# A change to a kernel

A Trainium2 kernel in raw Bass. Each change is traced through the code before it is run; then its result is given, and at the end why.

## The inputs

From the reference program:

~~~python
D_MODEL = 1024
BATCH = 1
SEQ = 256
DEPTH = 2
N_EVEN = (DEPTH + 1) // 2
N_ODD = DEPTH // 2
HEAD_DIM = 64
CONV_W = 3
A_W = D_MODEL // 2
B_W = D_MODEL - A_W
POOL_WINDOWS = (2, 4, 8, 16)
N_POOL = len(POOL_WINDOWS)
POOL_G = B_W // N_POOL
EV_IN_W = 3 * A_W + B_W
MIX_W = A_W + B_W
H_FOX = D_MODEL // (2 * HEAD_DIM)
H_MOBA = D_MODEL // (2 * HEAD_DIM)
H_ATT = H_FOX + H_MOBA
ATT_W = H_ATT * HEAD_DIM
OD_IN_W = 3 * ATT_W + H_FOX
ATTN_SCALE = HEAD_DIM ** -0.5
FOX_Q_BLOCK = 128
MOBA_BLOCK = 256
MOBA_TOPK = 3
MOBA_Q_CHUNK = 32
T5_BUCKETS = 32
T5_MAX_DIST = 128
FORGET_BIAS_INIT = 2.0
D_FF = 2816
RMS_EPS = 1e-6
DEPTH_2 = 1
N_SB_HEADS = 8
N_DIFF_HEADS = 4
N_DIFF_MAPS = 2 * N_DIFF_HEADS
SB_WIDTH = N_SB_HEADS * HEAD_DIM
DIFF_V_DIM = 2 * HEAD_DIM
DIFF_WIDTH = N_DIFF_HEADS * DIFF_V_DIM
DIFF_QK_WIDTH = N_DIFF_MAPS * HEAD_DIM
MIX_WIDTH = SB_WIDTH + DIFF_WIDTH
IN_PROJ_WIDTH = 3 * SB_WIDTH + 2 * DIFF_QK_WIDTH + DIFF_WIDTH
CONV_WIDTH = 3
PLE_DIM = 256
def setup_inputs(seed=0):
    out = dict(first_inputs(seed))
    for name, value in second_inputs(seed + 1).items():
        if name != "x":
            out[name + "_2"] = value
    return out
def setup_inputs(seed=0):
    import zlib
    import numpy as np
    out = dict(_drawn_inputs(seed))
    spreads = {}
    factors = {'ffn_conv_b': 5.917,
     'lambda_q1_2': 6.802,
     'lambda_k1_2': 5.757,
     'lambda_q2_2': 171.904,
     'g_subln_2': 2.678,
     'conv_b_2': 4.535,
     'g_ple_2': 24.791,
     'lambda_k2_2': 64.0}
    for name, (base, spread) in spreads.items():
        noise = np.random.default_rng([zlib.crc32(name.encode()), seed]).standard_normal(out[name].shape)
        drawn = base * np.exp(spread * noise) if base else spread * noise
        out[name] = jnp.asarray(drawn.astype(out[name].dtype))
    for name, factor in factors.items():
        out[name] = (out[name] * factor).astype(out[name].dtype)
    return out
~~~

## The kernel

This version passes the check below. Parts that the changes do not touch are left out, as marked.

~~~python
import math
from contextlib import ExitStack
import concourse.bass as bass
import numpy as np
from concourse import mybir
P = 128
SEQ = 256
D = 1024
DC = D // P
FF = 2816
FC = FF // P
HALF = FC // 2
HD = 64
HEADS = 8
PAIRS = 8
PLE = 256 // P
RING = 4
SLOT = HALF * P
SPAN = 3 * P
TAPS = 3
EPS = 1e-6
# ... lines 22 to 28 left out
PHASES = [("even_in", 4, DC), ("even_out", 2, DC), ("up0", 11, DC), ("down0", 4, HALF),
# ... lines 30 to 33 left out
VECTORS = [("mix0", DC), ("ffn0", DC), ("mix1", DC), ("ffn1", DC), ("attn2", DC), ("ffn2", DC),
# ... lines 35 to 37 left out
MID = 4
# ... lines 39 to 42 left out
def build_program(nc, streams, x_in, p_in, vectors_in, pool_in, gate_in, rel_in, onehot_in, count_in, out):
    f32, f32r = mybir.dt.float32, mybir.dt.float32r
    ALU, ACT, AX = mybir.AluOpType, mybir.ActivationFunctionType, mybir.AxisListType
    ds = bass.ds
    base, total = {}, 0
    for name, quads, _ in PHASES:
        base[name] = total
        total += quads
    follow = {PHASES[n][0]: PHASES[n + 1] for n in range(len(PHASES) - 1)}
    quads_of = {name: quads for name, quads, _ in PHASES}
    tiles_of = {name: tiles for name, _, tiles in PHASES}
    ys_base, n = {}, 0
    for name, chunks in (("even_in", 8), ("up0", FC), ("att0", PAIRS), ("up1", FC), ("att1", PAIRS), ("up2", FC)):
        ys_base[name] = n
# ... lines 57 to 72 left out
    with ExitStack() as ctx:
        def sb(name, shape, dt=f32):
            return ctx.enter_context(nc.sbuf_tensor(name, shape, dt))
        def sem(name):
            return ctx.enter_context(nc.semaphore(name))
        h = sb("h", [P, DC, SEQ])
        xs = sb("xs", [P, DC, 2, SEQ], f32r)
        ys = sb("ys", [P, FC, 2, SEQ], f32r)
# ... lines 81 to 84 left out
        qkv = sb("qkv", [P, 3 * DC, SEQ])
        bias = sb("bias", [P, HEADS + 1, SEQ])
        work = sb("work", [P, 5, 2 * SPAN])
        rstd = sb("rstd", [P, SEQ])
        acc = sb("acc", [P, SEQ])
        mid_acc = sb("mid_acc", [P, SEQ])
        mid_rstd = sb("mid_rstd", [P, SEQ])
        vec = sb("vec", [P, VECTOR_COLUMNS])
        gate_w = sb("gate_w", [P, DC, HEADS])
        ident = sb("ident", [P, P])
# ... lines 95 to 101 stand in the diff
        neg_fcum = sb("neg_fcum", [P, SEQ])
        row_max = sb("row_max", [P, 2, 4])
        row_sum = sb("row_sum", [P, 2, 4])
        row_inv = sb("row_inv", [P, 2, 4])
        row_forget = sb("row_forget", [P, 2, HEADS])
        lam = sb("lam", [P, 8])
        eps = sb("eps", [P, 1])
# ... lines 109 to 115 left out
        def slot(n, a, b):
            return work[:, n, a:b]
        def two(n, width):
            return work[:, n, 0:2 * width].rearrange("p (c t) -> p c t", c=2)
        def halves(n):
            return work[:, n, :].rearrange("p (c t) -> p c t", c=2)
# ... lines 122 to 128 stand in the diff
        even_c, even_a, even_b = slot(2, 0, SEQ), slot(2, 256, 512), slot(2, 512, 768)
        even_y, even_p = slot(3, 0, SEQ), slot(3, 256, 512)
        up_u, up_g = two(0, TAPS - 1 + SEQ), two(1, TAPS - 1 + SEQ)
        up_a, up_s, up_v = two(2, SEQ), two(3, SEQ), two(4, SEQ)
        gate_z, gate_l = work[0:HEADS, 3, 0:SEQ], work[0:HEADS, 3, 256:512]
        ple_z, ple_s, ple_t = halves(0), halves(1), halves(2)
        scores_sb = [halves(0), halves(1)]
# ... lines 136 to 150 stand in the diff
        vectors_landed = sem("vectors_landed")
        consts_landed = sem("consts_landed")
        hi_ready = sem("hi_ready")
        lo_ready = [sem(f"lo_ready{s}") for s in range(RING)]
        units_done = sem("units_done")
        bank_read = sem("bank_read")
# ... lines 157 to 160 left out
        stat_ready = sem("stat_ready")
        root_ready = sem("root_ready")
        mid_mean = sem("mid_mean")
        mid_root = sem("mid_root")
        yh_ready = sem("yh_ready")
        ys_ready = sem("ys_ready")
# ... lines 167 to 170 left out
        dve_step = sem("dve_step")
        act_step = sem("act_step")
        pooled_in = sem("pooled_in")
        pooled = sem("pooled")
        even_ready = sem("even_ready")
# ... lines 176 to 181 stand in the diff
        table_out = sem("table_out")
        toeplitz_out = sem("toeplitz_out")
        bias_landed = sem("bias_landed")
# ... lines 185 to 188 left out
        fgate_in = sem("fgate_in")
        fgate_log = sem("fgate_log")
        f_sums = sem("f_sums")
        f_turned = sem("f_turned")
        f_ready = sem("f_ready")
# ... lines 194 to 202 left out
        soft_done = sem("soft_done")
# ... lines 204 to 208 left out
        diff_y = sem("diff_y")
# ... lines 210 to 218 left out
        def each_quad(engine, first, end, body, steps=None, per_quad=0):
            if end - first < 2:
                for i in range(first, end):
                    body(i)
                return
            begun = steps.n if steps else 0
            with engine.Fori(first, end) as i:
                if steps:
                    steps.base, steps.n = (i - first) * per_quad + begun, 0
                body(i)
                if steps:
                    assert steps.n == per_quad, steps.n
            if steps:
                steps.base, steps.n = 0, begun + per_quad * (end - first)
# ... lines 233 to 235 left out
            def mark(self, instruction):
                self.n += 1
                instruction.then_inc(self.semaphore, 1)
                return self.base + self.n
            def wait(self, value):
                self.engine.wait_ge(self.semaphore, value)
            def __call__(self, instruction):
                self.wait(self.mark(instruction))
        block = ctx.enter_context(nc.Block())
# ... lines 245 to 269 left out
        def _(pool):
            steps = Steps(pool, pool_step)
            def split_phase(name, first, end):
                tiles = tiles_of[name]
                def split_quad(i):
                    q = i + base[name]
                    for s in POOL_SLOTS[name]:
                        pool.wait_ge(hi_ready, q * RING + s + 1)
                        nc.gpsimd.tensor_tensor(wl[:, s, 0:tiles * P], raw[:, s, 0:tiles * P],
                                                wh[:, s, 0:tiles * P].bitcast(f32), ALU.subtract).then_inc(lo_ready[s], 1)
                each_quad(pool, first, end, split_quad)
            def pick(out_ap, compare, fill, at, pattern, per_row):
                return nc.gpsimd.affine_select(out=out_ap, in_=out_ap, compare_op=compare, fill=fill, base=at, pattern=pattern,
# ... lines 283 to 289 stand in the diff
            steps(nc.gpsimd.memset(sel[:, :, :], 0.0))
# ... lines 291 to 297 stand in the diff
            split_phase("even_in", 3, 4)
            pick(sel[:, :, :], ALU.not_equal, HD ** 0.5, -HD, [[-1, HEADS], [0, P]], 1).then_inc(masks_ready, 1)
            for name, quads, _ in PHASES[1:]:
                split_phase(name, 0, quads)
        @block.scalar
        def _(act):
# ... lines 304 to 309 left out
            def round_ahead(name, i, s):
                target, q = ahead(name, i, s)
                if target:
                    round_unit(q, s, tiles_of[target])
            def phase(name, body):
                last = quads_of[name] - 1
                each_quad(act, 0, last, lambda i: body(i))
                body(last)
            def wait_square(n, m):
                act.wait_ge(square_used, m + (DC * n - 1))
            def square_chunk(m, parity):
                nc.scalar.activation(square[:, parity:parity + 1, :], h[:, ds(m, 1), :], ACT.Square).then_inc(square_ready, 1)
            def norm_chunk(n, m, parity):
                wait_square(n, m)
                nc.scalar.activation(xs[:, ds(m, 1), 0, :], h[:, ds(m, 1), :], ACT.Identity,
                                     scale=column(VECTORS[n][0], m)).then_inc(xh_ready, 1)
                if n == MID:
                    nc.scalar.activation(mid_square[:, parity:parity + 1, :], h[:, ds(m, 1), :], ACT.Square, scale=column("mid", m))
                square_chunk(m, parity)
# ... lines 329 to 338 stand in the diff
                for m in (2 * n, 2 * n + 1):
                    nc.scalar.activation(xs[:, m, 0, :], h[:, m, :], ACT.Identity, scale=column("mix0", m)).then_inc(xh_ready, 1)
                if n == 0:
# ... lines 342 to 355 left out
            def round_ys(chunk, source, scale=1.0, func=ACT.Copy):
                nc.scalar.activation(ys[:, chunk, 0, :], source, func, scale=scale).then_inc(yh_ready, 1)
# ... lines 358 to 369 left out
            def residual_out(name, n):
                def body(i):
                    for s in range(RING):
                        round_ahead(name, i, s)
                        act.wait_ge(bank_read, (i + base[name]) * RING + s + 1)
                        norm_chunk(n, i * RING + s, s % 2)
                phase(name, body)
            def residual_down(name, n):
                def body(i):
                    for s in range(RING):
                        round_ahead(name, i, s)
                        if s >= 2:
                            act.wait_ge(bank_read, (i + base[name]) * RING + 2 * (s - 1))
                            norm_chunk(n, i * 2 + (s - 2), s - 2)
# ... lines 384 to 409 stand in the diff
                    N = PAIRS * layer + n
                    act.wait_ge(relu_done, stick_before(N) + 1)
                    steps(nc.scalar.activation(stick_l, score_banks[:, :, 0:SPAN], ACT.Abs, scale=HD ** -0.5))
                    steps(nc.scalar.activation(stick_l, stick_l, ACT.Exp, scale=-1.0))
                    nc.scalar.activation(stick_l, stick_l, ACT.Ln, bias=1.0).then_inc(log1p_done, 1)
                def softmax_exp(n):
                    N = PAIRS * layer + n
                    act.wait_ge(logits_done, soft_before(N) + 1)
                    e = scores_sb[n % 2]
                    for half in range(2):
                        for b, (a, z) in enumerate(((0, P), (P, SPAN))):
                            at = 2 * b + half
                            last = nc.scalar.activation(e[:, half, a:z], e[:, half, a:z], ACT.Exp,
                                                        bias=row_max[:, n % 2, at:at + 1],
                                                        accum_out=row_sum[:, n % 2, at:at + 1])
                    last.then_inc(exp_done, 1)
                def copy_turned(n):
# ... lines 427 to 436 left out
                    nc.scalar.activation(qkv[:, 3 * n + 2, :].rearrange("p (b d) -> p b d", b=2), turned_banks[:, :, SPAN:SPAN + P],
                                         ACT.Copy).then_inc(turned_read, 1)
                def round_out(n):
                    N = PAIRS * layer + n
                    act.wait_ge(pv_done, N + 1)
# ... lines 442 to 450 stand in the diff
                    steps(nc.scalar.activation(diff_r, diff_x, ACT.Ln))
                    nc.scalar.activation(diff_r, diff_r, ACT.Exp, scale=-0.5).then_inc(diff_guess, 1)
                def is_diff(n):
# ... lines 454 to 473 stand in the diff
            def load_bias(layer):
                act.dma_start(bias[:, 0:HEADS, :], toeplitz_dram[layer * HEADS:(layer + 1) * HEADS].rearrange("h p k -> p h k"))\
                   .then_inc(bias_landed, 16)
# ... lines 477 to 481 left out
            up("up0", 0, ACT.Silu, FC, False)
            act.wait_ge(toeplitz_out, 16)
            load_bias(0)
            act.dma_start(bias[:, HEADS, :], toeplitz_dram[2 * HEADS]).then_inc(bias_landed, 16)
# ... lines 486 to 495 stand in the diff
            load_bias(1)
            up("up1", 1, ACT.Silu, FC, False)
# ... lines 498 to 518 left out
        def _(dve):
# ... lines 520 to 524 left out
            def split_ahead(name, i, s):
                target, q = ahead(name, i, s)
                if target and s not in POOL_SLOTS[target]:
                    split_unit(q, s, tiles_of[target])
            def phase(name, body, per_quad=0):
                last = quads_of[name] - 1
                each_quad(dve, 0, last, lambda i: body(i), steps, per_quad)
                body(last)
            def norm_low(n, m):
                dve.wait_ge(xh_ready, m + (DC * n + 1))
                nc.vector.scalar_tensor_tensor(xs[:, ds(m, 1), 1, :], h[:, ds(m, 1), :], column(VECTORS[n][0], m),
                                               xs[:, ds(m, 1), 0, :].bitcast(f32), ALU.mult, ALU.subtract).then_inc(xl_ready, 1)
            def add_square(n, m, parity):
                dve.wait_ge(square_ready, m + (DC * n + 1))
                dve.wait_ge(square_used, m + DC * n)
                if n == MID:
# ... lines 541 to 556 stand in the diff
            def low_ys(chunk, source, name, count):
                dve.wait_ge(yh_ready, count + (ys_base[name] + 1))
                nc.vector.tensor_tensor(ys[:, chunk, 1, :], source, ys[:, chunk, 0, :].bitcast(f32), ALU.subtract)\
                  .then_inc(ys_ready, 1)
            def tap(out_ap, padded, taps, chunk, chunks, k):
                return nc.vector.scalar_tensor_tensor(out_ap, padded[:, k:k + SEQ], column(taps, chunk + k * chunks), out_ap,
                                                      ALU.mult, ALU.add)
# ... lines 564 to 630 left out
                def body(i):
                    q = i + base[name]
                    for s in range(RING):
                        m = i * RING + s
                        dve.wait_ge(units_done, q * RING + s + 1)
                        nc.vector.tensor_tensor(h[:, ds(m, 1), :], h[:, ds(m, 1), :], proj[:, s:s + 1, 0:SEQ], ALU.add)\
                          .then_inc(bank_read, 1)
                        if s % 2:
                            split_ahead(name, i, s)
                        dve.wait_ge(bank_read, q * RING + s + 1)
                        norm_low(n, m)
                        add_square(n, m, s % 2)
                phase(name, body)
            def residual_down(name, n):
                clear_acc()
                def body(i):
                    q = i + base[name]
                    split_ahead(name, i, 1)
                    for c in range(2):
                        m = i * 2 + c
                        dve.wait_ge(units_done, q * RING + 3 + c)
                        nc.vector.tensor_tensor(h[:, ds(m, 1), :], h[:, ds(m, 1), :], proj[:, c:c + 1, 0:SEQ], ALU.add)\
                          .then_inc(bank_read, 2)
                        if c:
                            split_ahead(name, i, 3)
                        dve.wait_ge(bank_read, q * RING + 2 * c + 2)
                        norm_low(n, m)
                        add_square(n, m, c)
                phase(name, body)
            def up(name, layer, chunks, both):
# ... lines 661 to 705 stand in the diff
                    kind, c = order[n]
                    dve.wait_ge(s_done, N + 1)
# ... lines 708 to 717 left out
                    first = steps.mark(nc.vector.scalar_tensor_tensor(e[:, :, 0:P], S[:, :, 0:P], HD ** -0.5, b[:, :, P:SEQ],
# ... lines 719 to 732 left out
                def normalise(n):
# ... lines 734 to 749 left out
                    for b, (a, z) in enumerate(spans):
                        last = nc.vector.tensor_scalar(e[:, 1, a:z], e[:, 1, a:z], inv[:, 2 * b + 1:2 * b + 2], None, ALU.mult)
                    steps(last)
                    for b, (a, z) in enumerate(spans):
                        last = nc.vector.scalar_tensor_tensor(e[:, 0, a:z], e[:, 0, a:z], inv[:, 2 * b:2 * b + 1], e[:, 1, a:z],
                                                              ALU.mult, ALU.add)
                    last.then_inc(norm_done, 1)
                def relu(n):
# ... lines 758 to 761 left out
                    nc.vector.tensor_scalar(scores_sb[n % 2], score_banks[:, :, 0:SPAN], 0.0, None, ALU.max).then_inc(relu_done, 1)
                def softplus(n):
# ... lines 764 to 773 stand in the diff
                def diff_scale(n):
                    dve.wait_ge(diff_guess, n + 1)
# ... lines 776 to 818 stand in the diff
                if layer == 1:
                    steps.wait(normed)
            residual_out("even_out", 1)
            norm_scale(1)
            up("up0", 0, FC, False)
# ... lines 824 to 857 left out
        def _(pe):
# ... lines 859 to 873 left out
            ALL, LAST = range(DC), DC - 1
# ... lines 875 to 908 left out
            def down_phase(name, ys_name):
                def quad(i):
                    q = i + base[name]
                    for s in range(RING):
                        b, c = divmod(s, 2)
                        first = isinstance(i, int) and i == 0 and c == 0
                        ready = (lambda t: pe.wait_ge(ys_ready, ys_base[ys_name] + b * HALF + t + 1)) if first else None
                        unit(q, s, slot_bank(c), lambda t: from_ys(b * HALF + t), range(HALF), start=b == 0, stop=b == 1,
                             ready=ready, read=q * RING - 2 + 2 * c).then_inc(units_done, 1)
                quad(0)
                each_quad(pe, 1, quads_of[name], quad)
# ... lines 920 to 930 stand in the diff
                    N = PAIRS * layer + n
                    kind, c = order[n]
                    pe.wait_ge(bank_read, q0 * RING + 3 * n + 2)
                    if n >= 1:
                        if order[n - 1][0] == "stick":
# ... lines 936 to 938 left out
                    if kind == "fox":
                        pe.wait_ge(f_ready, 1)
                    for half in range(2):
                        rows = slice(HD * half, HD * half + HD)
                        bank = score_banks[:, half, :]
# ... lines 944 to 951 stand in the diff
                                                skip_group_check=True)
                        if kind == "fox":
                            pick = sel[rows, 2 * c + half, :]
                            nc.tensor.matmul(bank[:, 0:P], pick, neg_fcum[rows, 0:P], start=False, stop=False, skip_group_check=True)
                            last = nc.tensor.matmul(bank[:, P:SPAN], pick, neg_fcum[rows, :], start=False, stop=True,
                                                    skip_group_check=True)
# ... lines 958 to 968 stand in the diff
                    if order[n][0] == "stick":
                        pe.wait_ge(soft_done, stick_before(N) + 1)
                        for half in range(2):
# ... lines 972 to 982 stand in the diff
                        for half in range(1 if order[n][0] == "diff" else 2):
                            for b in range(3):
                                last = nc.tensor.transpose(turned_banks[:, half, b * P:(b + 1) * P], e[:, half, b * P:(b + 1) * P],
                                                           ident[:, :])
                    last.then_inc(t_done, 1)
                def weigh(n):
                    N = PAIRS * layer + n
# ... lines 990 to 995 stand in the diff
                        pe.wait_ge(ys_ready, ys_base[f"att{layer}"] + n)
                    if kind == "stick":
# ... lines 998 to 1000 left out
                    for half in range(1 if kind == "diff" else 2):
                        a, z = (0, P) if kind == "diff" else (HD * half, HD * half + HD)
                        bank = out_bank[a:z, :]
                        nc.tensor.matmul(bank, values(n, 0, a, z), w[:, half, 0:SEQ], start=True, stop=False)
                        last = nc.tensor.matmul(bank[:, P:SEQ], values(n, 1, a, z), w[:, half, SEQ:SPAN], start=False, stop=True)
                    last.then_inc(pv_done, 1)
                def diff_squares(n):
                    pe.wait_ge(diff_copied, n + 1)
                    nc.tensor.matmul(diff_stat, ones[:, :], diff_sq, start=True, stop=True).then_inc(diff_sum, 1)
# ... lines 1010 to 1034 stand in the diff
                    turn(j - 1)
                out_q = base[out_name]
                def out_unit(s, tiles, **flags):
                    ready = (lambda t: pe.wait_ge(ys_ready, ys_base[f"att{layer}"] + t + 1)) if s == 0 else None
                    return unit(out_q, s, slot_bank(s), from_ys, tiles, ready=ready, read=out_q * RING, **flags)
# ... lines 1040 to 1114 left out
def weight_units(w, order, split=1):
# ... lines 1116 to 1141 left out
    for layer, (w_up, w_down) in enumerate(((a["ffn_w_in"][0], a["ffn_w_out"][0]), (a["ffn_w_in"][1], a["ffn_w_out"][1]),
                                            (a["w_up_2"][0], a["w_down_2"][0]))):
# ... lines 1144 to 1186 left out
~~~

## The check

Each version is built for the chip and then run in the instruction-level simulator with its race detector on. The run must end, and the outputs must be finite and agree with the reference within bounds. A version can fail by a data race, a semaphore race, a deadlock, NaN or inf, wrong values, a read of memory that it has not written, or a refusal by the build. The simulator fills memory that was never written with NaN and refuses most reads of bytes that still belong to an earlier tile. The race detector takes semaphore waits and drains, with what follows from them, as order. Queue order serves between TensorE's matmuls and transposes, except in the row-tile case below; on another engine it does not order a compute instruction's write after an earlier compute instruction's read, whatever the distance. It also counts as data races, when nothing orders them, two engines on one PSUM bank and 32-partition quadrant, reads included; two matmuls from different row tiles of one tiling mode into one bank and quadrant; and two Pool instructions in which different Q7 cores both read or both write the same 16 partitions, the cores being counted from each operand's start partition. A wait on an engine's compute instruction covers its earlier compute instructions. Most reads of SBUF or PSUM bytes last written under another tensor's name are refused, padding included.

## Change 1, to the kernel above

~~~diff
--- before.py
+++ after.py
@@ -95,7 +95,6 @@
         ones = sb("ones", [P, P])
         neg_tri = sb("neg_tri", [P, P])
         neg_ones = sb("neg_ones", [P, P])
-        past = sb("past", [P, P])
         not_past = sb("not_past", [P, P])
         sel = sb("sel", [P, HEADS, P])
         fcum = sb("fcum", [P, SEQ])
@@ -122,7 +121,8 @@
         square = two(4, SEQ)
         root = slot(4, 512, 768)
         mid_square = two(3, SEQ)
-        mid_rstd_square = slot(3, 512, 768)
+        mid_sum = slot(3, 512, 768)
+        mid_rms = bias[:, HEADS, :]
         PAD = 16
         pool_u, pool_a, pool_b = slot(0, 0, PAD + SEQ), slot(0, 272, 272 + PAD + SEQ), slot(1, 0, PAD + SEQ)
         even_cv = slot(1, 272, 272 + TAPS - 1 + SEQ)
@@ -136,15 +136,19 @@
         probs_t = [halves(2), halves(3)]
         stick_l = halves(4)
         free = sel[:, :, :].rearrange("p a b -> p (a b)")
-        diff_o, diff_sq, diff_x, diff_r = (free[:, n * SEQ:(n + 1) * SEQ] for n in range(4))
+        diff_first, diff_sq, diff_x, diff_r = (free[:, n * SEQ:(n + 1) * SEQ] for n in range(4))
         diff_t = bias[:, HEADS, :]
+        diff_o = [diff_first, fcum[:, :]]
         first_squares = work[:, 0:3, :].rearrange("p a b -> p (a b)")[:, 0:DC * SEQ].rearrange("p (c t) -> p c t", c=DC)
         psum = ctx.enter_context(nc.psum_tensor("psum", [P, 8, 512], f32))
         proj, aux = psum[:, 0:RING, :], psum[:, RING:2 * RING, :]
         QKV_BANKS = 3
         score_banks, turned_banks = psum[:, 3:5, :], psum[:, 5:7, :]
         out_bank, diff_stat = psum[:, 7, 0:SEQ], psum[:, 7, SEQ:2 * SEQ]
-        gate_bank, forget_bank = psum[0:HEADS, 6, 0:SEQ], psum[:, 6, SEQ:SEQ + 2 * HEADS]
+        gate_bank, forget_bank = psum[0:HEADS, 7, SEQ:2 * SEQ], psum[:, 7, SEQ:SEQ + 2 * HEADS]
+        EARLY = QKV_BANKS
+        def qkv_bank(u):
+            return turned_banks[:, 0, 0:SEQ] if u == EARLY else psum[:, u % QKV_BANKS, 0:SEQ]
         stat, mid_stat = psum[:, 7, 0:SEQ], psum[:, 7, SEQ:2 * SEQ]
         raw_landed = [sem(f"raw_landed{s}") for s in range(RING)]
         x_landed = [sem(f"x_landed{n}") for n in range(4)]
@@ -176,6 +180,7 @@
         conv_begun = sem("conv_begun")
         conv_ready = sem("conv_ready")
         gated = sem("gated")
+        value_ready = sem("value_ready")
         inner_ready = sem("inner_ready")
         table_sum = sem("table_sum")
         table_ready = sem("table_ready")
@@ -283,7 +288,6 @@
                                                channel_multiplier=per_row)
             split_phase("even_in", 0, 1)
             nc.gpsimd.memset(neg_ones[:, :], -1.0)
-            nc.gpsimd.memset(past[:, :], 1.0)
             nc.gpsimd.memset(not_past[:, :], 0.0)
             nc.gpsimd.memset(neg_tri[:, :], -1.0)
             nc.gpsimd.memset(ident[:, :], 0.0)
@@ -291,7 +295,6 @@
             split_phase("even_in", 1, 2)
             pick(ident[:, :], ALU.not_equal, 1.0, 0, [[-1, P]], 1)
             pick(neg_tri[:, :], ALU.is_ge, 0.0, 0, [[-1, P]], 1)
-            pick(past[:, :], ALU.is_gt, 0.0, 0, [[1, P]], -1)
             pick(not_past[:, :], ALU.is_gt, NEG, 0, [[1, P]], -1)
             split_phase("even_in", 2, 3)
             steps(pick(sel[:, :, :], ALU.not_equal, HD ** 0.5, 0, [[-1, HEADS], [0, P]], 1))
@@ -329,10 +332,12 @@
             def norm_root(n):
                 nc.scalar.preload_act_table(ACT.Sqrt)
                 act.wait_ge(stat_ready, n + 1)
-                nc.scalar.activation(root, stat, ACT.Sqrt, bias=eps[:, :], scale=1.0 / D).then_inc(root_ready, 1)
                 if n == MID:
                     act.wait_ge(mid_mean, 1)
-                    nc.scalar.activation(root, mid_rstd_square, ACT.Sqrt, bias=eps[:, :], scale=1.0 / D).then_inc(mid_root, 1)
+                    nc.scalar.activation(root, mid_sum, ACT.Sqrt).then_inc(root_ready, 1)
+                    nc.scalar.activation(mid_rms, stat, ACT.Sqrt, bias=eps[:, :], scale=1.0 / D).then_inc(mid_root, 1)
+                else:
+                    nc.scalar.activation(root, stat, ACT.Sqrt, bias=eps[:, :], scale=1.0 / D).then_inc(root_ready, 1)
             act.wait_ge(vectors_landed, 16)
             for n in range(4):
                 act.wait_ge(x_landed[n], 16)
@@ -384,26 +389,35 @@
                 phase(name, body)
             def up(name, layer, func, chunks, both):
                 taps, bias_name = f"taps{layer}", f"bias{layer}"
-                nc.scalar.preload_act_table(func)
                 def last_tap(target, padded, chunk):
                     nc.scalar.activation(target, padded[:, 2:2 + SEQ], ACT.Identity, bias=column(bias_name, chunk),
                                          scale=column(taps, chunk + 2 * chunks)).then_inc(conv_begun, 1)
+                def round_product(p, c):
+                    act.wait_ge(inner_ready, p + (layer * FC + 1))
+                    nc.scalar.activation(ys[:, ds(p, 1), 0, :], up_a[:, c:c + 1, :], ACT.Copy).then_inc(yh_ready, 1)
                 def body(i):
                     q = i + base[name]
+                    begins = isinstance(i, int) and i == 0
                     for c in range(2):
                         p = i * 2 + c
+                        round_ahead(name, i, 2 * c)
+                        if begins and c == 0:
+                            nc.scalar.preload_act_table(func)
                         act.wait_ge(bank_read, q * RING + 2 * c + 1)
                         last_tap(up_a[:, c, :], up_u[:, c, :], p)
-                        round_ahead(name, i, 2 * c)
+                        if not (begins and c == 0):
+                            round_product(p - 1, 1 - c)
+                        round_ahead(name, i, 2 * c + 1)
                         if both:
                             act.wait_ge(bank_read, q * RING + 2 * c + 2)
                             last_tap(up_v[:, c, :], up_g[:, c, :], p + FC)
                         act.wait_ge(conv_ready, p + (layer * FC + 1))
                         nc.scalar.activation(up_s[:, c, :], up_a[:, c, :], func).then_inc(gated, 1)
-                        round_ahead(name, i, 2 * c + 1)
-                        act.wait_ge(inner_ready, p + (layer * FC + 1))
-                        nc.scalar.activation(ys[:, ds(p, 1), 0, :], up_a[:, c:c + 1, :], ACT.Copy).then_inc(yh_ready, 1)
-                phase(name, body)
+                last = quads_of[name] - 1
+                body(0)
+                each_quad(act, 1, last, body)
+                body(last)
+                round_product(FC - 1, 1)
             def attention(layer, name):
                 order = pairs[layer]
                 def log1p(n):
@@ -442,9 +456,9 @@
                     if order[n][0] != "diff":
                         round_ys(n, out_bank)
                         return
-                    if n:
-                        act.wait_ge(ys_ready, ys_base["att1"] + n)
-                    nc.scalar.activation(diff_o, out_bank, ACT.Copy)
+                    if n >= 2:
+                        act.wait_ge(ys_ready, ys_base["att1"] + n - 1)
+                    nc.scalar.activation(diff_o[n % 2], out_bank, ACT.Copy)
                     nc.scalar.activation(diff_sq, out_bank, ACT.Square).then_inc(diff_copied, 1)
                 def diff_root(n):
                     act.wait_ge(diff_mean, n + 1)
@@ -454,20 +468,30 @@
                     return 0 <= n < PAIRS and order[n][0] == "diff"
                 def round_next(u):
                     round_ahead(name, u // RING, u % RING)
+                def gate_logs():
+                    act.wait_ge(fgate_in, 1)
+                    steps(nc.scalar.activation(gate_l, gate_z, ACT.Abs))
+                    steps(nc.scalar.activation(gate_l, gate_l, ACT.Exp, scale=-1.0))
+                    nc.scalar.activation(gate_l, gate_l, ACT.Ln, bias=1.0).then_inc(fgate_log, 1)
                 for j in range(PAIRS + 2):
+                    late = 0 <= j - 1 < PAIRS and order[j - 1][0] == "stick"
                     if 0 <= j - 2 < PAIRS:
                         copy_turned(j - 2)
+                    if 0 <= j - 1 < PAIRS and not late:
+                        softmax_exp(j - 1)
                     if j < PAIRS:
                         round_next(3 * j)
-                    if 0 <= j - 1 < PAIRS:
-                        (log1p if order[j - 1][0] == "stick" else softmax_exp)(j - 1)
+                    if late:
+                        log1p(j - 1)
+                    if 0 <= j - 2 < PAIRS:
+                        round_out(j - 2)
                     if is_diff(j - 3):
                         act.wait_ge(diff_y, j - 2)
-                        round_ys(j - 3, diff_o)
-                    if 0 <= j - 2 < PAIRS:
-                        round_out(j - 2)
+                        round_ys(j - 3, diff_o[(j - 3) % 2])
                     if j < PAIRS:
                         round_next(3 * j + 1)
+                        if layer == 0 and j == 0:
+                            gate_logs()
                         round_next(3 * j + 2)
                     if is_diff(j - 2):
                         diff_root(j - 2)
@@ -486,10 +510,6 @@
             residual_down("down0", 2)
             norm_root(2)
             nc.scalar.preload_act_table_set("natural_log_exp_and_others")
-            act.wait_ge(fgate_in, 1)
-            steps(nc.scalar.activation(gate_l, gate_z, ACT.Abs))
-            steps(nc.scalar.activation(gate_l, gate_l, ACT.Exp, scale=-1.0))
-            nc.scalar.activation(gate_l, gate_l, ACT.Ln, bias=1.0).then_inc(fgate_log, 1)
             attention(0, "qkv0")
             residual_out("out0", 3)
             norm_root(3)
@@ -541,16 +561,12 @@
                     nc.vector.tensor_tensor(mid_acc[:, :], mid_acc[:, :], mid_square[:, parity, :], ALU.add)
                 nc.vector.tensor_tensor(acc[:, :], acc[:, :], square[:, parity, :], ALU.add).then_inc(square_used, 1)
             def norm_scale(n):
+                if n == MID:
+                    dve.wait_ge(stat_ready, n + 1)
+                    steps(nc.vector.tensor_scalar(mid_sum, stat, EPS / D, EPS * EPS, ALU.mult, ALU.add))
+                    nc.vector.scalar_tensor_tensor(mid_sum, mid_stat, 1.0 / D, mid_sum, ALU.mult, ALU.add).then_inc(mid_mean, 1)
                 dve.wait_ge(root_ready, n + 1)
-                if n != MID:
-                    steps(nc.vector.reciprocal(rstd[:, :], root))
-                    return
-                steps(nc.vector.reciprocal(mid_rstd[:, :], root))
-                steps(nc.vector.tensor_tensor(mid_rstd_square, mid_stat, mid_rstd[:, :], ALU.mult))
-                nc.vector.tensor_tensor(mid_rstd_square, mid_rstd_square, mid_rstd[:, :], ALU.mult).then_inc(mid_mean, 1)
-                dve.wait_ge(mid_root, 1)
                 steps(nc.vector.reciprocal(rstd[:, :], root))
-                steps(nc.vector.tensor_tensor(rstd[:, :], rstd[:, :], mid_rstd[:, :], ALU.mult))
             def scaled(out_ap, s, q):
                 dve.wait_ge(units_done, q * RING + s + 1)
                 return nc.vector.tensor_tensor(out_ap, proj[:, s, 0:SEQ], rstd[:, :], ALU.mult)
@@ -661,45 +677,51 @@
                 taps, bias_name = f"taps{layer}", f"bias{layer}"
                 nc.vector.memset(up_u[:, :, 0:2], 0.0)
                 steps(nc.vector.memset(up_g[:, :, 0:2], 0.0))
+                def product(p, c, value_unit):
+                    dve.wait_ge(gated, p + (layer * FC + 1))
+                    if both:
+                        dve.wait_ge(value_ready, p + 1)
+                    else:
+                        dve.wait_ge(bank_read, value_unit)
+                    value = up_v[:, c, :] if both else up_g[:, c, 2:2 + SEQ]
+                    nc.vector.tensor_tensor(up_a[:, c, :], up_s[:, c, :], value, ALU.mult).then_inc(inner_ready, 1)
+                def low_product(p, c):
+                    dve.wait_ge(yh_ready, p + (ys_base[name] + 1))
+                    nc.vector.tensor_tensor(ys[:, ds(p, 1), 1, :], up_a[:, c:c + 1, :], ys[:, ds(p, 1), 0, :].bitcast(f32),
+                                            ALU.subtract).then_inc(ys_ready, 1)
                 def body(i):
                     q = i + base[name]
+                    begins = isinstance(i, int) and i == 0
                     for c in range(2):
                         p = i * 2 + c
                         begun = (p + layer * FC) * (2 if both else 1) - (layer * FC if both else 0)
                         scaled(up_u[:, c, 2:2 + SEQ], 2 * c, q).then_inc(bank_read, 1)
+                        if not (begins and c == 0):
+                            product(p - 1, 1 - c, q * RING + 2 * c)
+                        dve.wait_ge(conv_begun, begun + 1)
+                        steps(tap(up_a[:, c, :], up_u[:, c, :], taps, p, chunks, 1))
+                        tap(up_a[:, c, :], up_u[:, c, :], taps, p, chunks, 0).then_inc(conv_ready, 1)
+                        split_ahead(name, i, 2 * c)
+                        if not (begins and c == 0):
+                            low_product(p - 1, 1 - c)
+                        scaled(up_g[:, c, 2:2 + SEQ], 2 * c + 1, q).then_inc(bank_read, 1)
                         if both:
-                            scaled(up_g[:, c, 2:2 + SEQ], 2 * c + 1, q).then_inc(bank_read, 1)
-                        dve.wait_ge(conv_begun, begun + 1)
-                        u = steps.mark(tap(up_a[:, c, :], up_u[:, c, :], taps, p, chunks, 1))
-                        value = up_g[:, c, 2:2 + SEQ]
-                        if both:
-                            value = up_v[:, c, :]
                             dve.wait_ge(conv_begun, begun + 2)
-                            v = steps.mark(tap(value, up_g[:, c, :], taps, p + FC, chunks, 1))
-                        steps.wait(u)
-                        tap(up_a[:, c, :], up_u[:, c, :], taps, p, chunks, 0).then_inc(conv_ready, 1)
-                        if both:
-                            steps.wait(v)
-                            v = steps.mark(tap(value, up_g[:, c, :], taps, p + FC, chunks, 0))
-                        else:
-                            scaled(value, 2 * c + 1, q).then_inc(bank_read, 1)
-                        split_ahead(name, i, 2 * c)
-                        dve.wait_ge(gated, p + (layer * FC + 1))
-                        if both:
-                            steps.wait(v)
-                        else:
-                            dve.wait_ge(bank_read, q * RING + 2 * c + 2)
-                        nc.vector.tensor_tensor(up_a[:, c, :], up_s[:, c, :], value, ALU.mult).then_inc(inner_ready, 1)
+                            steps(tap(up_v[:, c, :], up_g[:, c, :], taps, p + FC, chunks, 1))
+                            tap(up_v[:, c, :], up_g[:, c, :], taps, p + FC, chunks, 0).then_inc(value_ready, 1)
                         split_ahead(name, i, 2 * c + 1)
-                        dve.wait_ge(yh_ready, p + (ys_base[name] + 1))
-                        nc.vector.tensor_tensor(ys[:, ds(p, 1), 1, :], up_a[:, c:c + 1, :], ys[:, ds(p, 1), 0, :].bitcast(f32),
-                                                ALU.subtract).then_inc(ys_ready, 1)
-                phase(name, body, per_quad=6 if both else 2)
+                last, end = quads_of[name] - 1, (base[name] + quads_of[name]) * RING
+                body(0)
+                each_quad(dve, 1, last, body, steps, 4 if both else 2)
+                body(last)
+                product(FC - 1, 1, end)
+                low_product(FC - 1, 1)
             def attention(layer, name):
                 order = pairs[layer]
                 def read_out(u):
                     dve.wait_ge(units_done, base[name] * RING + u + 1)
-                    nc.vector.tensor_tensor(qkv[:, u, :], psum[:, u % QKV_BANKS, 0:SEQ], rstd[:, :], ALU.mult).then_inc(bank_read, 1)
+                    nc.vector.tensor_tensor(qkv[:, u, :], qkv_bank(u), rstd[:, :], ALU.mult).then_inc(bank_read, 1)
+                def split_next(u):
                     split_ahead(name, u // RING, u % RING)
                 def logits(n):
                     N = PAIRS * layer + n
@@ -764,10 +786,7 @@
                     N = PAIRS * layer + n
                     e = scores_sb[n % 2]
                     dve.wait_ge(log1p_done, stick_before(N) + 1)
-                    steps(nc.vector.scalar_tensor_tensor(e, stick_l, HD ** 0.5, e, ALU.mult, ALU.add))
-                    mask = past[:, :].unsqueeze(1).to_broadcast([P, 2, P])
-                    nc.vector.tensor_tensor(e[:, :, 0:P], e[:, :, 0:P], mask, ALU.mult)
-                    nc.vector.tensor_tensor(e[:, :, 2 * P:SPAN], e[:, :, 2 * P:SPAN], mask, ALU.mult).then_inc(soft_done, 1)
+                    nc.vector.scalar_tensor_tensor(e, stick_l, HD ** 0.5, e, ALU.mult, ALU.add).then_inc(soft_done, 1)
                 def diff_mean_square(n):
                     dve.wait_ge(diff_sum, n + 1)
                     nc.vector.tensor_scalar(diff_x, diff_stat, 1.0 / P, EPS, ALU.mult, ALU.add).then_inc(diff_mean, 1)
@@ -776,43 +795,57 @@
                     steps(nc.vector.tensor_tensor(diff_t, diff_r, diff_r, ALU.mult))
                     steps(nc.vector.scalar_tensor_tensor(diff_t, diff_t, -0.5, diff_x, ALU.mult, ALU.mult))
                     steps(nc.vector.scalar_tensor_tensor(diff_t, diff_t, 1.5, diff_r, ALU.add, ALU.mult))
-                    nc.vector.scalar_tensor_tensor(diff_o, diff_o, lam[:, 6:7], diff_t, ALU.mult, ALU.mult).then_inc(diff_y, 1)
+                    nc.vector.scalar_tensor_tensor(diff_o[n % 2], diff_o[n % 2], lam[:, 6:7], diff_t, ALU.mult, ALU.mult).then_inc(diff_y, 1)
                 def is_diff(n):
                     return 0 <= n < PAIRS and order[n][0] == "diff"
+                def forget_sums():
+                    dve.wait_ge(fgate_log, 1)
+                    dve.wait_ge(fgate_in, 1)
+                    steps(nc.vector.scalar_tensor_tensor(gate_z, gate_z, 0.0, gate_l, ALU.min, ALU.subtract))
+                    steps(nc.vector.tensor_tensor_scan(fcum[0:HEADS, :], neg_fcum[0:HEADS, :], gate_z, 0.0, ALU.add, ALU.add))
+                    nc.vector.tensor_scalar(neg_fcum[0:HEADS, :], fcum[0:HEADS, :], -1.0, None, ALU.mult)
+                    nc.vector.tensor_scalar(neg_fcum[HD:HD + HEADS, :], fcum[0:HEADS, :], -1.0, None, ALU.mult).then_inc(f_sums, 1)
                 if layer == 0:
                     dve.wait_ge(fgate_sum, 1)
                     steps(nc.vector.tensor_tensor(gate_z, gate_bank, rstd[0:HEADS, :], ALU.mult))
                     nc.vector.tensor_scalar(gate_z, gate_z, vec[0:HEADS, COLUMN["gate_bias"]:COLUMN["gate_bias"] + 1], None, ALU.add)\
                       .then_inc(fgate_in, 1)
                 for j in range(PAIRS + 2):
-                    if 0 <= j - 1 < PAIRS:
-                        (relu if order[j - 1][0] == "stick" else logits)(j - 1)
+                    turn = 0 <= j - 1 < PAIRS
+                    late = turn and order[j - 1][0] == "stick"
+                    if turn and not late:
+                        logits(j - 1)
                     if j < PAIRS:
                         read_out(3 * j)
+                    if turn:
+                        (relu if late else normalise)(j - 1)
+                    if j < PAIRS:
+                        split_next(3 * j)
+                    if is_diff(j - 3):
+                        diff_scale(j - 3)
+                        low_ys(j - 3, diff_o[(j - 3) % 2], f"att{layer}", j - 3)
+                    if 0 <= j - 2 < PAIRS and not is_diff(j - 2):
+                        low_ys(j - 2, out_bank, f"att{layer}", j - 2)
+                    if j < PAIRS:
+                        read_out(3 * j + 1)
+                    if late:
+                        softplus(j - 1)
+                    if j < PAIRS:
+                        split_next(3 * j + 1)
                     if layer == 0 and j == 0:
-                        dve.wait_ge(fgate_log, 1)
-                        dve.wait_ge(fgate_in, 1)
-                        steps(nc.vector.scalar_tensor_tensor(gate_z, gate_z, 0.0, gate_l, ALU.min, ALU.subtract))
-                        steps(nc.vector.tensor_tensor_scan(fcum[0:HEADS, :], neg_fcum[0:HEADS, :], gate_z, 0.0, ALU.add, ALU.add))
-                        nc.vector.tensor_scalar(neg_fcum[0:HEADS, :], fcum[0:HEADS, :], -1.0, None, ALU.mult)
-                        nc.vector.tensor_scalar(neg_fcum[HD:HD + HEADS, :], fcum[0:HEADS, :], -1.0, None, ALU.mult).then_inc(f_sums, 1)
+                        forget_sums()
+                    if j < PAIRS:
+                        read_out(3 * j + 2)
+                        split_next(3 * j + 2)
                     if layer == 0 and j == 1:
                         dve.wait_ge(f_turned, 1)
                         nc.vector.tensor_copy(row_forget[:, :, :], forget_bank.rearrange("p (b e) -> p b e", b=2)).then_inc(f_ready, 1)
                         dve.wait_ge(f_ready, 1)
-                    if is_diff(j - 3):
-                        diff_scale(j - 3)
-                        low_ys(j - 3, diff_o, f"att{layer}", j - 3)
-                    if 0 <= j - 2 < PAIRS and not is_diff(j - 2):
-                        low_ys(j - 2, out_bank, f"att{layer}", j - 2)
-                    if j < PAIRS:
-                        read_out(3 * j + 1)
-                    if 0 <= j - 1 < PAIRS:
-                        (softplus if order[j - 1][0] == "stick" else normalise)(j - 1)
-                    if j < PAIRS:
-                        read_out(3 * j + 2)
                     if is_diff(j - 2):
                         diff_mean_square(j - 2)
+                    if layer == 1 and j == 0:
+                        dve.wait_ge(mid_root, 1)
+                        steps(nc.vector.reciprocal(mid_rstd[:, :], mid_rms))
                     if layer == 1 and j < DC:
                         normed = steps.mark(nc.vector.scalar_tensor_tensor(h[:, j, :], h[:, j, :], column("mid", j), mid_rstd[:, :],
                                                                            ALU.mult, ALU.mult))
@@ -920,11 +953,9 @@
             def attention(layer, name, out_name, n_norm):
                 order = pairs[layer]
                 q0 = base[name]
-                def qkv_bank(u):
-                    return psum[:, u % QKV_BANKS, 0:SEQ]
                 def qkv_unit(u):
-                    unit(q0 + u // RING, u % RING, qkv_bank(u), from_xs, ALL, read=q0 * RING + u - QKV_BANKS + 1)\
-                        .then_inc(units_done, 1)
+                    read = q0 * RING + (0 if u == EARLY else u - QKV_BANKS + 1)
+                    unit(q0 + u // RING, u % RING, qkv_bank(u), from_xs, ALL, read=read).then_inc(units_done, 1)
                 def values(n, b, a, z):
                     return qkv[:, 3 * n + 2, b * P + a:b * P + z]
                 def scores(n):
@@ -944,8 +975,11 @@
                         q, k = qkv[rows, 3 * n, :], qkv[rows, 3 * n + 1, :]
                         if kind == "stick":
                             nc.tensor.matmul(bank[:, 0:SEQ], k[:, 0:P], q, start=True, stop=False, skip_group_check=True)
-                            last = nc.tensor.matmul(bank[:, SEQ:SPAN], k[:, P:SEQ], q[:, P:SEQ], start=False, stop=True,
-                                                    skip_group_check=True)
+                            nc.tensor.matmul(bank[:, SEQ:SPAN], k[:, P:SEQ], q[:, P:SEQ], start=False, stop=False,
+                                             skip_group_check=True)
+                            for block in (slice(0, P), slice(SEQ, SPAN)):
+                                last = nc.tensor.matmul(bank[:, block], ident[:, :], not_past[:, :], start=False, stop=True,
+                                                        skip_group_check=True)
                             continue
                         nc.tensor.matmul(bank[:, 0:P], q[:, 0:P], k[:, 0:P], start=True, stop=False, skip_group_check=True)
                         last = nc.tensor.matmul(bank[:, P:SPAN], q[:, P:SEQ], k, start=False, stop=kind != "fox",
@@ -958,11 +992,9 @@
                     last.then_inc(s_done, 1)
                 def turn(n):
                     N = PAIRS * layer + n
-                    pe.wait_ge(bank_read, q0 * RING + 3 * n + 3)
+                    pe.wait_ge(bank_read, q0 * RING + max(3 * n + 3, EARLY + 1))
                     if n >= 1:
                         pe.wait_ge(turned_read, N)
-                    elif layer == 0:
-                        pe.wait_ge(f_ready, 1)
                     for b in range(2):
                         nc.tensor.transpose(turned_banks[:, b, SPAN:SPAN + P], qkv[:, 3 * n + 2, b * P:(b + 1) * P], ident[:, :])
                     e = scores_sb[n % 2]
@@ -972,11 +1004,7 @@
                             bank = score_banks[:, half, :]
                             nc.tensor.matmul(bank[:, 0:SPAN], neg_tri[:, :], e[:, half, :], start=False, stop=False,
                                              skip_group_check=True)
-                            nc.tensor.matmul(bank[:, P:SEQ], neg_ones[:, :], e[:, half, SEQ:SPAN], start=False, stop=False,
-                                             skip_group_check=True)
-                            nc.tensor.matmul(bank[:, 0:P], ident[:, :], not_past[:, :], start=False, stop=False,
-                                             skip_group_check=True)
-                            last = nc.tensor.matmul(bank[:, SEQ:SPAN], ident[:, :], not_past[:, :], start=False, stop=True,
+                            last = nc.tensor.matmul(bank[:, P:SEQ], neg_ones[:, :], e[:, half, SEQ:SPAN], start=False, stop=True,
                                                     skip_group_check=True)
                     else:
                         pe.wait_ge(norm_done, soft_before(N) + 1)
@@ -990,6 +1018,10 @@
                     kind = order[n][0]
                     if n == 0:
                         pe.wait_ge(root_ready, n_norm + 1)
+                        if layer == 0:
+                            pe.wait_ge(f_ready, 1)
+                        else:
+                            pe.wait_ge(mid_root, 1)
                     elif order[n - 1][0] == "diff":
                         pe.wait_ge(diff_mean, n)
                     else:
@@ -1010,25 +1042,29 @@
                 begin(q0, (0, 1), qkv_bank, lambda s: q0 * RING + s - QKV_BANKS + 1, from_xs,
                       lambda t: pe.wait_ge(xl_ready, DC * n_norm + t + 1))
                 statistics(n_norm)
+                qkv_unit(2)
                 if layer == 0:
+                    pe.wait_ge(root_ready, n_norm + 1)
                     forget_gates()
-                qkv_unit(2)
                 for j in range(1, PAIRS):
                     late = order[j - 1][0] == "stick"
+                    if j == 1:
+                        qkv_unit(EARLY)
                     if not late:
                         scores(j - 1)
-                    qkv_unit(3 * j)
+                    if j > 1:
+                        qkv_unit(3 * j)
                     if late:
                         scores(j - 1)
                     if j >= 2:
                         weigh(j - 2)
+                    qkv_unit(3 * j + 1)
                     if layer == 0 and j == 1:
                         pe.wait_ge(f_sums, 1)
                         for b in range(2):
                             last = nc.tensor.transpose(forget_bank[:, b * HEADS:(b + 1) * HEADS], fcum[0:HEADS, b * P:(b + 1) * P],
                                                        ident[0:HEADS, 0:HEADS])
                         last.then_inc(f_turned, 1)
-                    qkv_unit(3 * j + 1)
                     qkv_unit(3 * j + 2)
                     if j >= 2 and order[j - 2][0] == "diff":
                         diff_squares(j - 2)
~~~

### Trace

1. The diff, hunk by hunk.
- `past` is removed.
- `mid_sum` takes slot 3, columns 512:768. `mid_rms` aliases `bias[:, HEADS, :]`.
- `diff_o` becomes two buffers: the first quarter of `sel`, and `fcum`.
- The gate and forget banks move from bank 6 to bank 7, columns 256 on.
- QKV unit 3 (`EARLY`) goes to bank 5. `value_ready` is added.
- Pool drops the `past` memset and its pick.
- ACT: `norm_root` for MID changes. `up` is pipelined by one product. `round_out`, the attention loop order and the place of `gate_logs` change.
- DVE: `norm_scale`, `up`, `read_out`/`split_next`, `softplus` without masks, `diff_scale` and the loop order change.
- PE: `qkv_bank`, the mask matmuls moved into `scores`, `turn`'s waits, `weigh(0)`'s waits, and the start of the loop change.

2. MID norm. Does the new formula agree? The old product is 1/sqrt(stat/D+eps) times 1/sqrt(mid_stat·mid_rstd²/D+eps), which equals 1/sqrt(mid_stat/D + eps·stat/D + eps²). The new `mid_sum` is exactly that radicand. Each DVE instruction takes one PSUM tensor. DVE reads bank 7 before `mid_mean`, and ACT reads `stat` only after `act.wait_ge(mid_mean, 1)`, so the two do not collide. PE next writes bank 7 in `weigh(0)`, after `pe.wait_ge(mid_root, 1)`. `mid_rms` is read at layer 1, j=0 inside `steps`, which waits, and `diff_t` is first written by DVE at j=3. Closed.

3. Bank 7 in layer 0. `forget_gates()` follows `pe.wait_ge(root_ready, n_norm + 1)`, so ACT has finished with `stat`. DVE reads `gate_bank` before `f_sums`, and PE transposes into the forget bank after `pe.wait_ge(f_sums, 1)`. `weigh(0)` waits `f_ready`. Closed by those three waits.

4. Unit 3 in bank 5. Its `read` is q0·4, so every earlier phase has been read out. `turn(0)` waits max(3, 4) = 4 reads, which includes DVE's `read_out(3)`. Unit 4 uses bank 1 and needs 2 reads. Unit 6 uses bank 0 and needs 4. At j=1 PE issues unit 3 and then `scores(0)`, while DVE runs `logits(0)` and then `read_out(3)`, so no cycle forms there.

5. `up`. At p=0 no product is taken. At p=1, `product(0, 0, q*RING+2)` waits for `gated` 1, which ACT gave in p=0, and for two reads, which cover units 0 and 1. ACT's `last_tap` for p=2 overwrites `up_a[:, 0]`. It waits for the read of unit 4, which DVE issues after `low_product(0, 0)` in p=1, so the earlier reader is covered. For `both`, `begun` in layer 2 is 2(p+2·22)−2·22 = 2p+44, matching 44 earlier increments. The final `product(21, 1, end)` and ACT's `round_product(21, 1)` pair up. Per-quad steps are 4 with `both`, 2 without, matching the two or four `steps` calls. Closed.

6. Stick masks. `not_past` is NEG where column ≤ row, and scores have keys on partitions and queries on columns, so blocks 0:128 and 256:384 are the diagonal ones. With NEG in place `relu` gives 0 and the log1p term vanishes for a large finite NEG, so `e` is 0 there, as the multiply by `past` made it. NEG's value is left out, but the old code added the same tensor by the same identity matmul.

7. Order of pair kinds in layer 1. The list is in left-out lines, but the semaphores fix it. `diff_copied`, `diff_sum` and `diff_mean` rise once per diff pair, while their waits use `n + 1` with n the pair index. Such waits can be met only if the diff pairs are the first indices. There are four diff pairs (N_DIFF_HEADS = 4) and four stick pairs (8 stick heads), so diff takes n = 0..3 and stick 4..7.

8. The two `diff_o` buffers. `round_out(2)` waits for `ys_ready` base+1, so chunk 0 has been finished by DVE's `low_ys(0)`, and that itself followed ACT's rounding. `round_out(3)` waits base+2. Reuse is ordered. `fcum` is fully written by ACT before it is read in layer 1.

9. ACT's new order: `round_out(j - 2)` now comes before `round_ys(j - 3, diff_o[(j - 3) % 2])`. Does `yh_ready` still count chunks in order? While both are diff, `round_out` raises only `diff_copied`, so it does. At j=5, `round_out(3)` is diff and then chunk 2 is rounded. `yh_ready` stands at base+3, for chunks 0, 1, 2.

At j=6, `round_out(4)` is stick: it waits `pv_done` and executes `round_ys(n, out_bank)`, so `yh_ready` becomes base+4 for chunk 4. Only then does ACT wait `diff_y` 4 and round chunk 3, giving base+5.

10. DVE at j=6 runs `diff_scale(3)` and then `low_ys(3, diff_o[1], "att1", 3)`, which waits `dve.wait_ge(yh_ready, count + (ys_base[name] + 1))` = base+4. That value is now reached by chunk 4. Could something else hold DVE back until chunk 3 is rounded? `low_ys` has no other wait, and `diff_scale(3)` waits only `diff_guess` and its own steps. Could chunk 4's rounding be held back behind chunk 3? `weigh(4)` takes the branch `order[n - 1][0] == "diff"` and waits `diff_mean` 4, not `ys_ready`, so it is not.

So DVE reads `ys[:, 3, 0, :]` with nothing ordering it after ACT's write of it. It also reads `diff_o[1]` just after its own last write, the one marked `diff_y`, with no wait reaching that completion. The Trainium skill's VectorE page says that back-to-back same-engine read-after-write is not safe without a semaphore. Formerly the `yh_ready` wait supplied both orders, through ACT's wait on `diff_y`.

11. Class. Both increments come from ACT in issue order, so base+4 always means chunk 4. That is not a count two unordered increments compete for. The unordered accesses are to `ys` chunk 3 and to `fcum`. The bytes of `ys` were written before under the same name, so no NaN fill is read.

12. Weighing. The other moves trace as ordered, and no cycle of waits appeared. The fault at layer 1, j=6 stands on every schedule, since ACT's program order fixes it. Wrong values in chunk 3 could follow, but the unordered accesses come first. The forecast is a data race.

Verdict before the run: it fails with a data race (chance of passing: 4 in 100).

### Result

The version failed with a data race.

~~~text
RaceCondition: Single-core race (core 0)
READ(fcum) without proper synchronization with prior op WRITE(fcum) which is DVE instruction #785, but this READ is only synchronized with DVE instructions through #784.
Prior Instruction I-3831 : DVE TensorScalarPtr wait:S[dve_step]>=163 out=[dt.float32@fcum_set:[[256, 128], [1, 256]]] in=[dt.float32@fcum_set:[[256, 128], [1, 256]], dt.float32@lam_set+6:[[8, 128], [1, 1]], dt.float32@bias_set+2048:[[2304, 128], [1, 256]]] op0=AluOpType.mult reverse0=False op1=AluOpType.mult reverse1=False apply_transpose=False is_tensor_scalar_addr=False is_scalar_tensor_tensor=True is_tensor_tensor_scan=False negate_second_output=False  update:S[diff_y]++1
Current Instruction I-3833 : DVE TensorTensor wait:S[yh_ready]>=64 out=[dt.float32r@ys_set+1792:[[11264, 128], [1, 256]]] in=[dt.float32@fcum_set:[[256, 128], [1, 256]], dt.float32@ys_set+1536:[[11264, 128], [1, 256]]] op=AluOpType.subtract  update:S[ys_ready]++1
~~~

## Trying a fix

Steps 9 and 10 found this fault. The awaited `yh_ready` of 64 is base 60 plus 4, reached by chunk 4; the read of `fcum` in #786 therefore lacks order after #785, the `diff_y` writer. A repair can restore chunk order in ACT where diff gives way to stick, leaving diff-to-diff turns as changed.

~~~diff
--- before.py
+++ after.py
@@ -484,9 +484,11 @@
                     if late:
                         log1p(j - 1)
-                    if 0 <= j - 2 < PAIRS:
+                    if is_diff(j - 2):
                         round_out(j - 2)
                     if is_diff(j - 3):
                         act.wait_ge(diff_y, j - 2)
                         round_ys(j - 3, diff_o[(j - 3) % 2])
+                    if 0 <= j - 2 < PAIRS and not is_diff(j - 2):
+                        round_out(j - 2)
                     if j < PAIRS:
                         round_next(3 * j + 1)
~~~

At j=6 ACT now waits `diff_y` 4 and rounds chunk 3 at base+4, then chunk 4 at base+5, so the wait for 64 orders both reads. The new risk is a deadlock, but `diff_scale(3)` needs only `diff_guess` 4 from j=5 and the earlier `relu(5)`, neither of which needs `round_out(4)`. Counts are unchanged. A fault in the last `up`, which runs after this point, could still show, though its waits trace as closed. Chance of passing: 87 in 100.

The patched version passed the check.

The pass confirms that restoring chunk order at the diff-to-stick turn cures the race, with unchanged counts; the patched version was not run on a chip. It gives up only the early `round_out(4)` at j=6. A separate semaphore for the diff roundings, awaited before their `low_ys`, should also serve once the `yh_ready` counts are recounted; it was not run. #786 is inferred; the message numbers #785 and #784. "needs only `diff_guess` 4 from j=5 and the earlier `relu(5)`" omits `read_out(3 * j)`, which DVE issues before `diff_scale(3)`. That `relu(5)` does not need `round_out(4)` rests in part on left-out lines of `relu` and `scores`; the run ended, which fits it.

## Why change 1 failed

A counting wait stands for its chunk as long as the increments keep the order for which its value was computed. Before the change, ACT waited for `diff_y` and rounded the diff chunk ahead of `round_out`, so the wait on `yh_ready` carried DVE's own write back to DVE through ACT. The Trainium skill's VectorE page says that the drain does not make a same-engine read-after-write safe. A chip could be harmed too: DVE can read a stale `fcum` tail, and `ys` chunk 3 before ACT writes it (not run).

The trace in hindsight. Steps 9 and 10 decided it, and they hold. Of the two unordered reads in step 10, the message names the one of `fcum`; the one of `ys` chunk 3 went unreported, and the repaired order covers both. Step 7 inferred diff pairs at 0 to 3 from semaphore counts because `pairs` is left out; the message's access to `fcum` fits that. Step 6 rested on NEG's unseen value; the patched version keeps the moved masks and passes the check.

To carry over. When a change swaps two calls that raise one counting semaphore, recheck every wait on that count by the chunk it stands for, above all where the pair kind switches. Also check which same-engine write-then-read that wait was carrying through another engine.
